# A change to a kernel

A Trainium2 kernel in raw Bass. Each change is traced through the code before it is run; then its result is given, and at the end why.

## The inputs

From the reference program:

~~~python
D_MODEL = 1024
BATCH = 1
SEQ = 256
DEPTH = 2
D_FF = 2816
FFN_HALF = 0.5
DN_HEAD_DIM = 128
DN_HEADS = D_MODEL // 128
DN_WIDTH = DN_HEADS * DN_HEAD_DIM
DN_CONV = 4
DN_CHUNK = 64
SB_HEAD_DIM = 128
SB_HEADS = D_MODEL // 128
SB_WIDTH = SB_HEADS * SB_HEAD_DIM
SB_BLOCK = 128
IN_SIZES = (3 * DN_WIDTH, DN_WIDTH, DN_HEADS, DN_HEADS, SB_WIDTH, SB_WIDTH, SB_WIDTH, D_MODEL, D_MODEL)
N_IN = 4 * DN_WIDTH + 2 * DN_HEADS + 3 * SB_WIDTH + 2 * D_MODEL
RMS_EPS = 1e-6
L2_EPS = 1e-6
GRID_W = 64
Q_BLOCK = 128
ROPE_THETA = 10000.0
EPS = 1e-6
MLA_HEADS = 6
MLA_NOPE = 64
MLA_ROPE = 32
MLA_V = 64
MLA_Q_RANK = 256
MLA_KV_RANK = 128
GQA_HEADS = 6
GQA_KV_HEADS = 2
GQA_DIM = 64
GMLP_GROUPS = 4
GMLP_DIM = 64
GMLP_CHUNK = 128
W_A = MLA_HEADS * MLA_V
W_B = GQA_HEADS * GQA_DIM
W_C = GMLP_GROUPS * GMLP_DIM
D_MIX = W_A + W_B + W_C
IN_SPLITS = (MLA_Q_RANK, MLA_KV_RANK, MLA_ROPE, W_B, GQA_KV_HEADS * GQA_DIM, GQA_KV_HEADS * GQA_DIM, 2 * W_C)
D_IN = 1568
MEM_HEADS = 4
def setup_inputs(seed=0):
    out = dict(first_inputs(seed))
    for name, value in second_inputs(seed + 1).items():
        if name != "x":
            out[name + "_2"] = value
    return out
def setup_inputs(seed=0):
    import zlib
    import numpy as np
    out = dict(_drawn_inputs(seed))
    spreads = {}
    factors = {'mla_q_norm_2': 3.368,
     'gqa_q_norm_2': 4.169,
     'gqa_k_norm_2': 4.681,
     'gmlp_v_norm_2': 3.744,
     'gmlp_b_s_2': 4.189,
     'mem_x_norm_2': 8.0,
     'mem_kv_norm_2': 8.0,
     'ffn_conv_b_2': 8.0}
    for name, (base, spread) in spreads.items():
        noise = np.random.default_rng([zlib.crc32(name.encode()), seed]).standard_normal(out[name].shape)
        drawn = base * np.exp(spread * noise) if base else spread * noise
        out[name] = __import__('jax').numpy.asarray(drawn.astype(out[name].dtype))
    for name, factor in factors.items():
        out[name] = (out[name] * factor).astype(out[name].dtype)
    return out
~~~

## The kernel

This version passes the check below. Parts that the changes do not touch are left out, as marked.

~~~python
from contextlib import ExitStack
from itertools import chain
import numpy as np
import concourse.bass as bass
from concourse import mybir
F32 = mybir.dt.float32
F32R = mybir.dt.float32r
ALU = mybir.AluOpType
ACT = mybir.ActivationFunctionType
AX_X = mybir.AxisListType.X
P = 128
D = 1024
S = 256
ST = S // P
KB = D // P
# ... lines 16 to 19 left out
RING = 3
UNIT = 2048
# ... lines 22 to 24 left out
H = P // 2
# ... lines 26 to 35 left out
MLA_H, GQA_H = 6, 6
MLA_DK, NOPE, ROPE = 96, 64, 32
MIX2_UNITS = 9 + 4 + 4 + 2 + 2
LAYER2_TURNS = (MIX2_UNITS + FFN_UNITS) // RING
# ... lines 40 to 49 stand in the diff
    _w += CONST_W.get(_name, 128)
CONST_TOTAL = _w
def constants():
    c = np.zeros((P, CONST_TOTAL), np.float32)
    def put(name, value):
        at, w = CONST_AT[name]
        c[:value.shape[0], at:at + value.shape[1]] = value
# ... lines 57 to 61 left out
    rot = np.zeros((P, P), np.float32)
    rot[np.arange(1, P, 2), np.arange(0, P, 2)] = -1.0
    rot[np.arange(0, P, 2), np.arange(1, P, 2)] = 1.0
    put("rot", rot)
    put("chunk", ((j // CHUNK == i // CHUNK) & (j <= i)).astype(np.float32))
    put("half", np.tile(np.eye(H, dtype=np.float32), (2, 1)))
# ... lines 68 to 71 left out
    before = (j < i).astype(np.float32)
# ... lines 73 to 75 left out
    def table(d_rot):
        t = np.arange(S, dtype=np.float32)
        row, col = np.floor(t / 64), t % 64
        n = d_rot // 4
        inv = (np.float32(10000.0) ** (-np.arange(n, dtype=np.float32) / np.float32(n))).astype(np.float32)
        ang = np.concatenate([row[:, None] * inv, col[:, None] * inv], axis=-1).astype(np.float32)
        return np.repeat(np.cos(ang), 2, axis=1).T.astype(np.float32), np.repeat(np.sin(ang), 2, axis=1).T.astype(np.float32)
# ... lines 83 to 88 stand in the diff
    put("scan", np.broadcast_to((np.arange(S) % CHUNK != 0).astype(np.float32), (P, S)))
    return c
class Steps:
    def __init__(self, names):
        self.names = list(names)
        assert len(set(self.names)) == len(self.names)
        self.count = len(self.names)
    def at(self, stage, name):
        return self.count * stage + (self.names.index(name) + 1)
class Own:
    def __init__(self, eng, sem):
        self.eng, self.sem, self.n = eng, sem, 0
    def restart(self):
        self.eng.sem_clear(self.sem)
        self.n = 0
    def link(self, ins):
        self.n += 1
        ins.then_inc(self.sem, 1)
        self.eng.wait_ge(self.sem, self.n)
# ... lines 108 to 111 left out
DELTA_PE = Steps(["turned"] + sum([[f"p{i}"] + (["eg"] if i == 2 else []) + [f"q{i}"] for i in range(LEVELS)], [])
                 + ["uw", "kv0", "ws1", "o", "osum"])
DELTA_ACT = Steps(["blocks", "uw", "query", "osq", "ors"])
DELTA_DVE = Steps(sum([[f"p{i}", f"y{i}"] + ([f"x{i}"] if i + 1 < LEVELS else []) for i in range(LEVELS)], [])
                  + ["qdec", "s0", "v1", "osq"])
PRE_ACT = Steps(["sq", "rs"])
SB_PE = Steps(["z", "tri", "pv"])
SB_ACT = Steps(["soft", "w", "o"])
SB_DVE = Steps(["nsp", "ex", "o"])
ROWS_ACT = Steps(["ln", "eg", "high"])
ROWS_DVE = Steps(["y", "g", "beg", "low", "cols"])
ROW_LOW = 32
def scores_order(n):
# ... lines 125 to 135 stand in the diff
ME_ORDER = [f"{kind}{b}" for kind in "stv" for b in range(ME_BATCHES)]
ME_PE = Steps(ME_ORDER)
ME_ACT = Steps([f"{kind}{b}" for kind in ("e", "pt", "oh") for b in range(ME_BATCHES)])
ME_DVE = Steps(["q0", "q1"] + [f"{kind}{b}" for kind in ("mx", "pn", "ol") for b in range(ME_BATCHES)])
# ... lines 140 to 178 left out
def mix1_unit(r):
    kind, c = MIX1_ORDER[r]
    n = 128 if kind in "ba" or (kind, int(c)) == ("gb", 3) else 256
    start = {"q": 0, "k": D, "v": 2 * D, "z": 3 * D, "b": B_COL, "a": A_COL, "sq": SB_COL, "sk": SB_COL + D,
             "sv": SB_COL + 2 * D, "ga": GA_COL, "gb": GB_COL, "wa": 0, "wb": 0, "wo": 0}[kind]
# ... lines 184 to 190 stand in the diff
def build_program(nc, a, const, out):
    ctx = ExitStack()
    with ctx:
        def sb(name, shape, dt=F32):
            return ctx.enter_context(nc.sbuf_tensor("sb_" + name, shape, dt))
        def sem(name):
            return ctx.enter_context(nc.semaphore(name))
        ps = ctx.enter_context(nc.psum_tensor("ps", [P, 8, 512], F32))
        raw = sb("raw", [P, RING, UNIT])
# ... lines 200 to 203 left out
        hT_h, hT_l = (hT_both[:, i] for i in range(2))
        o_h = sb("o_h", [P, KB, S], F32R)
        o_l = sb("o_l", [P, KB, S], F32R)
        qT = sb("qT", [P, KB, S])
        kT = sb("kT", [P, KB, S])
        vT = sb("vT", [P, KB, S])
        zT = sb("zT", [P, KB, S])
        tok = sb("tok", [P, ST, D])
        sq = sb("sq", [P, 2, 512])
        rs = sb("rs", [P, 2, 512])
        decay, attn, yinv = (sb(n, [P, 512]) for n in ("decay", "attn", "yinv"))
# ... lines 215 to 234 left out
        rstd = sb("rstd", [P, 8])
        row = sb("row", [P, S])
# ... lines 237 to 249 left out
        def cc(name):
            at, w = CONST_AT[name]
            return cst[:, at:at + w]
        def over(ap, n, axis=1):
            v = ap.unsqueeze(axis)
            shape = list(v.shape)
            shape[axis] = n
            return v.to_broadcast(shape)
        def halves(bank):
# ... lines 259 to 264 stand in the diff
        result = qT[:].rearrange("p (t k) n -> p t (k n)", t=ST)
        ident = cc("ident")
        cn_h, cn_l = hT_h[:, 0:3, :], hT_l[:, 0:3, :]
        gain_rows, gain_first = sb("gain_rows", [KB, P]), sb("gain_first", [P, KB])
        start_loaded, ident_loaded = sem("start_loaded"), sem("ident_loaded")
        gain_loaded, gain_turned, gain_ready = sem("gain_loaded"), sem("gain_turned"), sem("gain_ready")
        last_scaled, last_half = sem("last_scaled"), sem("last_half")
        x_loaded = [sem("x_loaded0"), sem("x_loaded1")]
# ... lines 273 to 278 stand in the diff
        rstd_ready, xn_ready, tr_ready, hh_ready, h_ready = (sem(n) for n in ("rstd_ready", "xn_ready", "tr_ready", "hh_ready", "h_ready"))
        x_ready = sem("x_ready")
        diag_ready, row_turned, row_ready = sem("diag_ready"), sem("row_turned"), sem("row_ready")
        exact_ready, exact_high, exact_low = sem("exact_ready"), sem("exact_high"), sem("exact_low")
        unit_scaled = sem("unit_scaled")
        half_done, memory_half, gate_scaled = sem("half_done"), sem("memory_half"), sem("gate_scaled")
        sil_ready, gate_used, up_used, act_ready = (sem(n) for n in ("sil_ready", "gate_used", "up_used", "act_ready"))
        bank_free = [sem("bank_free0"), sem("bank_free1")]
        rows_act, rows_dve, rows_pe = sem("rows_act"), sem("rows_dve"), sem("rows_pe")
        pre_pe, pre_act, pre_dve = sem("pre_pe"), sem("pre_act"), sem("pre_dve")
        fr_pe, fr_act, fr_dve = sem("front_pe"), sem("front_act"), sem("front_dve")
        out_done = sem("delta_out")
        dl_pe, dl_act, dl_dve = sem("delta_pe"), sem("delta_act"), sem("delta_dve")
        sb_pe, sb_act, sb_dve = sem("sb_pe"), sem("sb_act"), sem("sb_dve")
        gates_ready = sem("gates_ready")
        merged_ready = sem("merged_ready")
        m2_pe, m2_act, m2_dve = sem("m2_pe"), sem("m2_act"), sem("m2_dve")
        me_pe, me_act, me_dve = sem("me_pe"), sem("me_act"), sem("me_dve")
        mem_loaded, mem_rstd, mem_kv = sem("mem_loaded"), sem("mem_rstd"), sem("mem_kv")
        out_ready, out_stored = sem("out_ready"), sem("out_stored")
        act_own, dve_own = sem("act_own"), sem("dve_own")
# ... lines 300 to 314 left out
        def _(sp):
            def load(b, k, src, kk, n):
                slot = k % RING
                sp.wait_ge(lo_ready, RING * b + (k + 1))
                sp.sem_inc(loads_begun, 1)
                dst = raw[:, slot, 0:kk * n].rearrange("p (k n) -> p k n", k=kk)
                sp.dma_start(dst, src).then_inc(raw_loaded[slot], 16)
            def load_heads(b, k, src):
                slot = k % RING
                sp.wait_ge(lo_ready, RING * b + (k + 1))
                sp.sem_inc(loads_begun, 1)
                dst = raw[:, slot, 0:4 * 384].rearrange("p (k j h e) -> p k j h e", k=4, j=3, h=2)
                src = src.rearrange("o (k p) (h j e) -> p (o k) h j e", p=P, h=2, j=3)
                for h in range(2):
# ... lines 329 to 334 stand in the diff
                return of_layer(w, l)[:, bass.ds(r0, n), :].rearrange("o (k p) n -> p (o k) n", p=P)
            def ffn(w_in, w_out, l, b, between=None):
                gate = lambda k, c, bb=0: load(b + bb, k, cols(w_in, l, 256 * c, 256), 8, 256)
                up = lambda k, c, bb=0: load(b + bb, k, cols(w_in, l, DFF + 256 * c, 256), 8, 256)
# ... lines 339 to 345 left out
            def rest_of_constants():
                sp.dma_start(cst[:, 2 * P:CONST_TOTAL], const[:, 2 * P:CONST_TOTAL]).then_inc(start_loaded, 16)
            def next_vectors():
                sp.wait_ge(vec_taken, 1)
                layer1_vectors(sp, 1)
            x_rows = a["x"].rearrange("o (t p) d -> p (o t) d", p=P)
            for t in range(ST):
                sp.dma_start(x[:, t, :], x_rows[:, t, :]).then_inc(x_loaded[t], 16)
            sp.dma_start(cst[:, 0:2 * P], const[:, 0:2 * P]).then_inc(ident_loaded, 16)
            for l in range(DEPTH):
                b = LAYER1_TURNS * l
                ffn("ffn1_w_in", "ffn1_w_out", l, b, rest_of_constants if l == 0 else None)
                for r in range(MIX1_UNITS):
                    kind, _, c0, n = mix1_unit(r)
# ... lines 360 to 362 left out
            with sp.Fori(0, DEPTH) as l:
                sp.wait_ge(x_ready, updates(3 * l + (3 * DEPTH - 1)))
                sp.sem_inc(loads_begun, 1)
                sp.wait_ge(vec_taken, l + DEPTH)
                sp.wait_ge(zeroed, 1)
                sp.dma_start(memx, a["mem_2"].rearrange("o (t p) d -> p (o t) d", p=P)).then_inc(mem_loaded, 16)
                sp.dma_start(attn[:].rearrange("p (g q) -> p g q", g=4),
                             of_layer("gmlp_w_s_2", l).rearrange("o g p q -> p (o g) q")).then_inc(vec_loaded, 16)
                sp.dma_start(lmat[:, 0:S], of_layer("gmlp_v_norm_2", l).partition_broadcast(P).rearrange("p o n -> p (o n)")).then_inc(vec_loaded, 16)
                for at, name, n in ((V2_MIX, "mix_norm_2", 8), (V2_CQ, "mla_q_norm_2", 2), (V2_CKV, "mla_kv_norm_2", 1),
                                    (V2_ON, "out_norm_2", 8), (V2_MEMX, "mem_x_norm_2", 8), (V2_MEMKV, "mem_kv_norm_2", 8),
                                    (V2_FFN, "ffn_norm_2", 8), (V2_CB, "ffn_conv_b_2", 44)):
                    sp.dma_start(stage[at:at + n, 0, :], of_layer(name, l).rearrange("o (r n) -> (o r) n", n=P)).then_inc(vec_loaded, 16)
                for at, name in ((V2_GQ, "gqa_q_norm_2"), (V2_GK, "gqa_k_norm_2")):
                    for half in range(2):
                        sp.dma_start(stage[at:at + 1, 0, 64 * half:64 * half + 64], of_layer(name, l)).then_inc(vec_loaded, 16)
                sp.dma_start(stage[V2_BS:V2_BS + 4, 0, :], of_layer("gmlp_b_s_2", l).rearrange("o g p -> (o g) p")).then_inc(vec_loaded, 16)
                taps = of_layer("ffn_conv_w_2", l).rearrange("o j (r n) -> (o j) r n", n=P)
                for j in range(3):
# ... lines 382 to 388 stand in the diff
                        load(b, r, cols("w_in_2", l, c0, n), 8, n)
                load(b, 7, rows("mla_w_uq_2", l, 0, 256), 2, 576)
                load(b, 8, rows("mla_w_ukv_2", l, 0, 128), 1, 768)
                for m in range(4):
                    load(b, 9 + m, cols("mem_w_kv_2", l, 256 * m, 256), 8, 256)
# ... lines 394 to 400 left out
            sp.wait_ge(x_ready, updates(6 * DEPTH - 1))
            sp.dma_start(gain_row, a["final_norm_2"].partition_broadcast(P)).then_inc(start_loaded, 16)
            for t, c in ((0, slice(0, D)), (1, slice(D // 2, D))):
                sp.wait_ge(out_ready, t + 1)
                sp.dma_start(out.rearrange("o (t p) d -> p (o t) d", p=P)[:, t, c], result[:, t, c]).then_inc(out_stored, 16)
            sp.wait_ge(out_stored, 16 * (ST + 1))
        @block.gpsimd
        def _(pool):
            pool.sem_inc(lo_ready, RING)
            for u, width in enumerate(WIDTHS):
                if u == 0:
                    continue
                slot = u % RING
                pool.wait_ge(hi_ready, u + 1)
                if u < RING:
                    pool.wait_ge(lo_ready, RING + u)
# ... lines 417 to 422 left out
        def _(pe):
# ... lines 424 to 426 left out
            def weights(k, kk, n):
                slot = k % RING
                return [w[:, slot, 0:kk * n].rearrange("p (k n) -> p k n", k=kk) for w in (hi, lo)]
# ... lines 430 to 433 left out
            def product(dst, pairs, first=True, last=True):
                n = 0
                for (ah, al), (bh, bl) in pairs:
                    for s, m in ((ah, bh), (al, bh), (ah, bl)):
                        ins = mm(dst, s, m, start=first and n == 0, stop=last and n == 3 * len(pairs) - 1)
                        n += 1
                return ins
# ... lines 441 to 494 left out
            def unscaled_part(b, k, bank, q, k0, k1):
# ... lines 496 to 498 left out
                for t in range(ST):
                    tt_ = slice(t * P, (t + 1) * P)
# ... lines 501 to 636 left out
                def tile(buf, c, p):
                    i, t = probs[p]
                    return buf[:, 2 * c + i, t * P:(t + 1) * P]
# ... lines 640 to 752 left out
            def stick(l, c):
                g = NPAIR * l + c
                wa = lambda name: pe.wait_ge(sb_act, SB_ACT.at(g, name))
                wv = lambda name: pe.wait_ge(sb_dve, SB_DVE.at(g, name))
# ... lines 757 to 768 left out
                for i in range(2):
                    n0 = rsf[:, 384 * i:384 * i + S]
                    n1 = rsf[:, 384 * i + S:384 * (i + 1)]
# ... lines 772 to 860 left out
            def mixer2(l, b, q):
                wa = lambda name: pe.wait_ge(m2_act, M2_ACT.at(l, name))
                wv = lambda name: pe.wait_ge(m2_dve, M2_DVE.at(l, name))
                col = lambda v, k, c0, n: tuple(w[:, k, c0:c0 + n] for w in v)
# ... lines 865 to 874 left out
                pe.wait_ge(xn_ready, ST * 2 * l + ST)
                for g in range(2):
                    turn_memx(g)
                feature_part(b, 0, 0, q, 4, KB)
# ... lines 879 to 888 stand in the diff
                    arrived(b, u)
                    w = weights(u, 4, 384)
                    for j in range(3):
                        pairs = []
                        for c in range(4):
                            pairs.append((col(w, c, P * j, P), hb(4 * (u - 2) + c)))
# ... lines 895 to 906 stand in the diff
                wa("sq")
                flat = lambda v: v.rearrange("p k n -> p (k n)")
                mm(ps[:, 0, 0:S], cc("ones"), kT[:, 0, :], start=True, stop=False)
                mm(ps[:, 0, 0:S], cc("ones"), kT[:, 1, :], start=False, stop=True)
                mm(ps[:, 0, S:2 * S], cc("ones"), kT[:, 2, :], start=True, stop=True)
                mm(ps[:, 2, :], cc("halves"), flat(kT[:, 3:5, :]), start=True, stop=True)
                mm(ps[:, 3, :], cc("halves"), flat(kT[:, 5:7, :]), start=True, stop=True).then_inc(m2_pe, 1)
# ... lines 914 to 924 stand in the diff
                w = weights(7, 2, 576)
                QB, KBANK = (0, 1, 5), (4, 6, 7)
                for h in range(MLA_H):
# ... lines 928 to 934 stand in the diff
                    ins = product(ps[:, KBANK[h // 2], (h % 2) * S:(h % 2 + 1) * S], [(col(w, 0, P * h, P), (cn_h[:, 2, :], cn_l[:, 2, :]))])
                ins.then_inc(m2_pe, 1)
                wa("qa")
                for j in range(3):
# ... lines 939 to 944 stand in the diff
                    ins = product(ps[:, 2 + t, 0:384], [((cn_h[:, 2, tt_], cn_l[:, 2, tt_]), vals)])
                ins.then_inc(unit_done, 1)
                wa("kk")
                def turn_out(i):
# ... lines 949 to 970 left out
                def attention():
                    yield
                    for step in scores_order(M2_BATCHES):
                        kind, beta = step[0], int(step[1:])
                        bank = 2 * (beta % 2)
                        if kind == "s":
# ... lines 977 to 984 stand in the diff
                                    else:
                                        r = slice(64 * i, 64 * i + 64)
                                        left, right = qT[r, beta - 3, tt_], qT[r, 3, :]
                                    ins = mm(ps[:, bank + i, t * S:(t + 1) * S], left, right, start=True, stop=True)
                            ins.then_inc(m2_pe, 1)
                            if beta == 0:
                                wv("vn")
                                for t in range(ST):
                                    for g in range(4):
                                        c0 = t * S + g * 64
                                        ins = mm(ps[:, 6, c0:c0 + 64], plev[:, g * P:(g + 1) * P], yinv[:, c0:c0 + 64], start=True, stop=True)
                                ins.then_inc(m2_pe, 1)
                        elif kind == "t":
                            wa(f"e{beta}")
                            weights_out((sqf, rsf)[beta % 2], 4).then_inc(m2_pe, 1)
# ... lines 1000 to 1004 left out
                        else:
                            wa(f"pt{beta}")
                            buf = (qT[:, 4:8, :], zT[:, 0:4, :])[beta % 2]
                            for i in range(2):
                                for t in range(ST):
                                    dst = ps[:, bank, (i * ST + t) * 64:(i * ST + t + 1) * 64]
                                    for kt in range(ST):
                                        if beta < 3:
# ... lines 1013 to 1019 stand in the diff
                def mem_parts(r):
                    if r == 10:
                        wv("mix")
# ... lines 1023 to 1042 left out
            def memory(l, b, q):
                wa = lambda name: pe.wait_ge(me_act, ME_ACT.at(l, name))
                wv = lambda name: pe.wait_ge(me_dve, ME_DVE.at(l, name))
                n = 3 * l + (3 * DEPTH + 1)
                enter(3 * l + (3 * DEPTH + 1), n, q + 3, b, ((17, 6), (18, 7)), MEMORY_BANKS, MEMORY_ROW, 3, src=oT)
                for step in ME_ORDER:
# ... lines 1049 to 1063 left out
                    else:
                        wa(f"pt{beta}")
                        buf = (kT[:, 4:8, :], zT[:, 0:4, :])[beta % 2]
                        for i in range(2):
                            h = 2 * beta + i
                            for kt in range(ST):
                                val = mem_v[:, kt, h * P:(h + 1) * P]
                                ins = mm(ps[:, bank, i * S:(i + 1) * S], val, buf[:, i * ST + kt, :], start=kt == 0, stop=kt == ST - 1)
                        ins.then_inc(me_pe, 1)
                def out_part(m, t, c0, c1):
                    wh, wl = weights(19 + m, 4, 512)
                    tt_ = slice(t * P, (t + 1) * P)
# ... lines 1076 to 1101 left out
        def _(act):
# ... lines 1103 to 1105 left out
            def split(b, k, width=UNIT):
                slot = k % RING
# ... lines 1108 to 1419 left out
            def done(b, r):
                act.wait_ge(unit_done, RING * b + (r + RING + 1))
            def two_next(b, r):
                if r + 2 < MIX2_UNITS:
                    split(b, r + 2, MIX2_WIDTHS[r + 2])
            def mixer2(l, b, q):
                wp = lambda name: act.wait_ge(m2_pe, M2_PE.at(l, name))
# ... lines 1427 to 1436 stand in the diff
                fn(kT[:, 0:2, :], two(ps[:, 0, :]), ACT.Square)
# ... lines 1438 to 1462 stand in the diff
                done(b, 6)
                for dst, bank in ((xinv, 6), (yinv, 7)):
                    for t in range(ST):
                        ins = fn(dst[:, t * S:(t + 1) * S], ps[:, bank, t * S:(t + 1) * S], ACT.Gelu_apprx_tanh, scale=rstd[:, t:t + 1])
                sig(ins)
# ... lines 1468 to 1484 left out
                def mem_out(r):
# ... lines 1486 to 1488 left out
                    fn(dst, two(ps[:, 7 - m, :]), ACT.Copy).then_inc(mem_kv, 1)
                segs = ((0, 384), (384, 768), (768, D))
                spare = levels[:].rearrange("p (t k) n -> p t (k n)", t=ST)
                def segment(i):
                    c0, c1 = segs[i]
# ... lines 1494 to 1513 left out
            def attention(order, wp, wv, sig, scale, pts, bank, after, last=None):
                for step in order:
                    kind, beta = step[0], int(step[1:])
                    w = beta % 2
                    if kind == "s":
                        wv(f"mx{beta}")
                        pbuf = (sqf, rsf)[w]
                        for i in range(2 * ST):
                            ins = fn(pbuf[:, i * S:(i + 1) * S], ps[:, 2 * w + i // ST, (i % ST) * S:(i % ST + 1) * S], ACT.Exp,
                                     bias=negmax[:, w, i:i + 1], scale=scale(beta), accum_out=psum_p[:, w, i:i + 1])
# ... lines 1524 to 1532 left out
            def memory(l, b, n, q):
                wp = lambda name: act.wait_ge(me_pe, ME_PE.at(l, name))
                wv = lambda name: act.wait_ge(me_dve, ME_DVE.at(l, name))
                sig = lambda ins: ins.then_inc(me_act, 1)
# ... lines 1537 to 1548 left out
            def conv_ffn(l, b):
                F0, G0 = NCH * l + 2 * NCH * DEPTH, NCH * l
                def silu(j, dst):
                    act.wait_ge(gate_used, G0 + j + 1)
                    act.wait_ge(act_ready, F0 + j + 1)
                    fn(dst, decay[:].rearrange("p (k n) -> p k n", n=S), ACT.Silu).then_inc(sil_ready, 1)
# ... lines 1555 to 1572 left out
            for l in range(DEPTH):
                own.restart()
                b = LAYER2_TURNS * l + DEPTH * LAYER1_TURNS
                n, q = 3 * l + 3 * DEPTH, 5 * l + 3 * DEPTH
                split(b, 0)
                act.preload_act_table_set(LOGS)
                act.wait_ge(mem_loaded, 16 * l + 16)
# ... lines 1580 to 1585 stand in the diff
                    high_pair(q, g, gain2(V2_MIX), hT_h, AFTER_FFN_BANKS[g])
                act.wait_ge(heads_loaded[0], 80 * l + 80)
                two_next(b, 0)
                squares(n)
# ... lines 1590 to 1607 left out
            fn(result[:, 1, 0:D // 2], result[:, 1, 0:D // 2], ACT.Copy, scale=rstd[:, 1:2]).then_inc(last_half, 1)
# ... lines 1609 to 1611 left out
        def _(dve):
            own = Own(dve, dve_own)
            V = nc.vector
            tt, stt, ts = V.tensor_tensor, V.scalar_tensor_tensor, V.tensor_scalar
            def low_pair(q, g, gain, dst_h, dst_l, bank, at=0):
                dve.wait_ge(hh_ready, 4 * q + (g + 1))
                for i in range(2):
                    k = 2 * g + i
                    to = (k + at) % KB
# ... lines 1621 to 1623 left out
            def by_row(v):
                return tt(v, v, over(row[:], 2), ALU.mult)
# ... lines 1626 to 1894 left out
                own.link(V.tensor_tensor_scan(out=g_r[:, :], data0=cc("scan")[h8, :], data1=gates, initial=0.0, op0=ALU.mult, op1=ALU.add))
# ... lines 1896 to 1946 left out
            for l in range(DEPTH):
# ... lines 1948 to 1950 left out
                if l == 0:
                    dve.wait_ge(gain_turned, 1)
                    V.tensor_copy(gain_first[:, :], ps[:, 1, 0:KB]).then_inc(gain_ready, 1)
                    dve.wait_ge(gain_ready, 1)
                    for g in range(4):
# ... lines 1956 to 1958 left out
                        if g == 3:
                            ins.then_inc(lo_ready, 1)
# ... lines 1961 to 1976 left out
            def mixer2(l, b, q):
                wp = lambda name: dve.wait_ge(m2_pe, M2_PE.at(l, name))
                wa = lambda name: dve.wait_ge(m2_act, M2_ACT.at(l, name))
                me = lambda name: dve.wait_ge(m2_dve, M2_DVE.at(l, name))
                sig = lambda ins: ins.then_inc(m2_dve, 1)
                v2 = lambda c: vec2[:, c:c + 1]
                two = lambda v: v.rearrange("p (k n) -> p k n", n=S)
# ... lines 1984 to 2023 stand in the diff
                sig(ins)
                h = slice(0, 96)
                turned = tok[h].rearrange("p t (k n) -> p (t k) n", n=S)[:, 0:6, :]
                def rope(k0, k1):
                    own.link(tt(kT[h, k0:k1, :], kT[h, k0:k1, :], over(cc("cosa")[h, :], k1 - k0), ALU.mult))
# ... lines 2029 to 2047 left out
                def seg(i, t):
                    c0, c1 = ((0, 384), (384, 768), (768, D))[i]
# ... lines 2050 to 2054 left out
                for beta in range(M2_BATCHES):
# ... lines 2056 to 2069 left out
                    for i in range(2):
                        c0 = 64 * (2 * beta + i) if beta < 3 else 384 + 64 * (beta - 3 + 3 * i)
# ... lines 2072 to 2091 left out
            def memory(l, b, n, q):
                wp = lambda name: dve.wait_ge(me_pe, ME_PE.at(l, name))
                wa = lambda name: dve.wait_ge(me_act, ME_ACT.at(l, name))
                sig = lambda ins: ins.then_inc(me_dve, 1)
# ... lines 2096 to 2125 left out
            def conv_ffn(l, b):
                F0, G0 = NCH * l + 2 * NCH * DEPTH, NCH * l
                def convolve(dst, src, blk):
                    for i in range(2):
                        c0 = i * S
                        ins = ts(dst[:, c0:c0 + S], src[:, i, :], vcol(V2_TAP[1], blk, i), vcol(V2_CB, blk, i), ALU.mult, ALU.add)
                    own.link(ins)
                    for i in range(2):
                        c0 = i * S
# ... lines 2135 to 2137 left out
                    for i in range(2):
                        c0 = i * S
# ... lines 2140 to 2208 left out
~~~

## The check

Each version is built for the chip and then run in the instruction-level simulator with its race detector on. The run must end, and the outputs must be finite and agree with the reference within bounds. A version can fail by a data race, a semaphore race, a deadlock, NaN or inf, wrong values, a read of memory that it has not written, or a refusal by the build. The simulator fills memory that was never written with NaN and refuses most reads of bytes that still belong to an earlier tile. The race detector takes semaphore waits and drains, with what follows from them, as order. Queue order serves between TensorE's matmuls and transposes, except in the row-tile case below; on another engine it does not order a compute instruction's write after an earlier compute instruction's read, whatever the distance. It also counts as data races, when nothing orders them, two engines on one PSUM bank and 32-partition quadrant, reads included; two matmuls from different row tiles of one tiling mode into one bank and quadrant; and two Pool instructions in which different Q7 cores both read or both write the same 16 partitions, the cores being counted from each operand's start partition. A wait on an engine's compute instruction covers its earlier compute instructions. Most reads of SBUF or PSUM bytes last written under another tensor's name are refused, padding included.

## Change 1, to the kernel above

~~~diff
--- before.py
+++ after.py
@@ -40,10 +40,12 @@
 V2_MIX, V2_CQ, V2_CKV, V2_GQ, V2_GK, V2_ON, V2_MEMX, V2_MEMKV, V2_FFN, V2_CB, V2_BS = 0, 8, 10, 11, 12, 13, 21, 29, 37, 45, 89
 V2_TAP = (128, 128 + 44, 256)
 V2_LOADS = 18
-W2_COLS = [(0, 256), (256, 160), (416, 384), (416, 384), (800, 256), (1056, 256), (1312, 256)]
+W2_COLS = [(0, 256), None, (416, 384), (416, 384), None, (1056, 256), (1312, 256)]
+W2_PIECES = {1: ((256, P), (800, P)), 4: ((928, P), (384, ROPE))}
+GV = P + ROPE
 CONSTS = ["ident", "ones", "halves", "tri", "rot", "chunk", "half", "inv0", "inv1", "inv2", "inv3", "inv4", "inv5",
-          "sbneg", "sbadd", "cosa", "sina", "cosb", "sinb", "scan"]
-CONST_W = {**{f"inv{n}": 64 for n in range(6)}, "half": 64, "sbneg": 384, "sbadd": 384, "cosa": 256, "sina": 256, "cosb": 256, "sinb": 256, "scan": 256}
+          "sbneg", "sbadd", "cosa", "sina", "cosb", "sinb", "cosk", "sink", "scan"]
+CONST_W = {**{f"inv{n}": 64 for n in range(6)}, "half": 64, "cosk": 64, "sink": 64, "sbneg": 384, "sbadd": 384, "cosa": 256, "sina": 256, "cosb": 256, "sinb": 256, "scan": 256}
 CONST_AT, _w = {}, 0
 for _name in CONSTS:
     CONST_AT[_name] = (_w, CONST_W.get(_name, 128))
@@ -83,6 +85,9 @@
     ca, sa = table(ROPE)
     put("cosa", np.concatenate([np.ones((NOPE, S), np.float32), ca]))
     put("sina", np.concatenate([np.zeros((NOPE, S), np.float32), sa]))
+    by_token = lambda v: v.T.reshape(ST, P, ROPE).transpose(1, 0, 2).reshape(P, ST * ROPE)
+    put("cosk", by_token(ca))
+    put("sink", by_token(sa * np.tile([-1.0, 1.0], ROPE // 2)[:, None]).astype(np.float32))
     cb, sbb = table(64)
     put("cosb", np.concatenate([cb, cb]))
     put("sinb", np.concatenate([sbb, sbb]))
@@ -125,11 +130,11 @@
     return ["s0", "s1", "t0", "v0"] + sum([[f"t{i}"] + ([f"s{i + 1}"] if i + 1 < n else []) + [f"v{i}"] for i in range(1, n)], [])
 M2_BATCHES = 6
 M2_SEG_AFTER = 3
-M2_PE = Steps(["sums", "wst", "rope", "kup", "qrope", "qrope2", "s0", "mix"] + scores_order(M2_BATCHES)[1:])
+M2_PE = Steps(["sums", "wst", "kturn", "rope", "kup", "qrope", "qrope2", "s0", "mix"] + scores_order(M2_BATCHES)[1:])
 M2_ACT = Steps(["sq", "gv", "rs", "wst", "gelu", "vrs", "qa", "kk", "kv", "e0"]
                + sum([[f"pt{b}"] + ([f"e{b + 1}"] if b + 1 < M2_BATCHES else []) + (["seg2", "seg0"] if b == M2_SEG_AFTER else [])
                       for b in range(M2_BATCHES)], []) + ["seg1"])
-M2_DVE = Steps(["gn", "cn", "gr", "kpe", "vn", "qr", "qr1", "qr2", "mx0", "mix"]
+M2_DVE = Steps(["kr", "kpe", "gn", "cn", "gr", "vn", "qr", "qr1", "qr2", "mx0", "mix"]
                + sum([([f"mx{b + 1}"] if b + 1 < M2_BATCHES else []) + (["segs"] if b == M2_SEG_AFTER + 1 else []) + [f"o{b}"]
                       for b in range(M2_BATCHES)], []))
 ME_BATCHES = 2
@@ -184,7 +189,7 @@
     return kind, c, start + int(256 * c), n
 def mix1_width(r):
     return KB * mix1_unit(r)[3] if r < MIX1_UNITS else UNIT
-MIX2_WIDTHS = [2048, 1280, 1536, 1536, 2048, 2048, 2048, 1152, 768] + [UNIT] * 12
+MIX2_WIDTHS = [2048, 2048, 1536, 1536, 1280, 2048, 2048, 1152, 768] + [UNIT] * 12
 FFN_WIDTHS = [UNIT] * FFN_UNITS
 WIDTHS = (DEPTH * (FFN_WIDTHS + [mix1_width(r) for r in range(MIX1_UNITS)] + FFN_WIDTHS)
           + DEPTH * (MIX2_WIDTHS + FFN_WIDTHS))
@@ -259,6 +264,8 @@
             return ps[:, bank:bank + 2, 0:S]
         def in_one(bank):
             return ps[:, bank, :].rearrange("p (k n) -> p k n", n=S)
+        roots = tok[:].rearrange("p t (k n) -> p (t k) n", n=S)
+        key_rope = rs[:, 0, 0:ST * 96].rearrange("p (t n) -> p t n", t=ST)
         row_blocks = tuple(o[:, k, :] for o, k in ((o_h, 6), (o_h, 7)))
         row_parts = tuple(o[0:ROW_LOW + HEADS, :] for o in row_blocks)
         gain_row = vT[:, 0:4, :].rearrange("p k n -> p (k n)")
@@ -273,6 +280,7 @@
         loads_begun = sem("loads_begun")
         raw_loaded = [sem(f"raw_loaded{i}") for i in range(RING)]
         heads_loaded = [sem("heads_loaded0"), sem("heads_loaded1")]
+        pieces_loaded = sem("pieces_loaded")
         hi_ready, lo_ready, unit_done = sem("hi_ready"), sem("lo_ready"), sem("unit_done")
         vec_loaded, vec_taken, vec_ready = sem("vec_loaded"), sem("vec_taken"), sem("vec_ready")
         zeroed, eps_ready = sem("zeroed"), sem("eps_ready")
@@ -329,6 +337,14 @@
                     for j in range(3):
                         done = heads_loaded[k % 2] if h + j else raw_loaded[slot]
                         sp.dma_start(dst[:, :, j, h, :], src[:, :, h, j, :]).then_inc(done, 16)
+            def load_pieces(b, k, l):
+                slot = k % RING
+                sp.wait_ge(lo_ready, RING * b + (k + 1))
+                sp.sem_inc(loads_begun, 1)
+                (c0, n0), (c1, n1) = W2_PIECES[k]
+                dst = raw[:, slot, 0:KB * (n0 + n1)].rearrange("p (k n) -> p k n", k=KB)
+                sp.dma_start(dst[:, :, 0:n0], cols("w_in_2", l, c0, n0)).then_inc(raw_loaded[slot], 16)
+                sp.dma_start(dst[:, :, n0:n0 + n1], cols("w_in_2", l, c1, n1)).then_inc(pieces_loaded, 16)
             def cols(w, l, c0, n):
                 return of_layer(w, l)[:, :, bass.ds(c0, n)].rearrange("o (k p) n -> p (o k) n", p=P)
             def rows(w, l, r0, n):
@@ -382,7 +398,11 @@
                     dst = stage[44 * (j % 2):44 * (j % 2) + 44, 1 + j // 2, :]
                     sp.dma_start(dst, taps[j]).then_inc(vec_loaded, 16)
                 b = LAYER2_TURNS * l + DEPTH * LAYER1_TURNS
-                for r, (c0, n) in enumerate(W2_COLS):
+                for r in range(len(W2_COLS)):
+                    if r in W2_PIECES:
+                        load_pieces(b, r, l)
+                        continue
+                    c0, n = W2_COLS[r]
                     if r in (2, 3):
                         load_heads(b, r, of_layer("w_in_2", l)[:, 512 * (r - 2):512 * (r - 1), c0:c0 + n])
                     else:
@@ -879,10 +899,10 @@
                 for g in range(2, 4):
                     turn_memx(g)
                 arrived(b, 1)
-                w = weights(1, 8, 160)
+                w = weights(1, 8, 256)
                 hb = lambda c: (hT_h[:, c, :], hT_l[:, c, :])
                 product(ps[:, 1, 0:S], [(col(w, c, 0, P), hb(c)) for c in range(KB)])
-                product(ps[0:96, 1, S:2 * S], [(col(w, c, 64, 96), hb(c)) for c in range(KB)]).then_inc(unit_done, 1)
+                product(ps[:, 1, S:2 * S], [(col(w, c, P, P), hb(c)) for c in range(KB)]).then_inc(unit_done, 1)
                 pe.wait_ge(h_ready, 4 * q + 8)
                 turn_row(3 * l + 3 * DEPTH, MIX2_ROW)
                 for u in (2, 3):
@@ -895,12 +915,11 @@
                         ins = product(ps[:, 2 + j, 0:S], pairs, u == 2, u == 3)
                     ins.then_inc(unit_done, 1)
                 arrived(b, 4)
-                w = weights(4, 8, 256)
-                product(ps[:, 5, 0:S], [(col(w, c, 0, P), hb(c)) for c in range(KB)])
+                w = weights(4, 8, GV)
                 for t in range(ST):
                     tt_ = slice(t * P, (t + 1) * P)
-                    ins = product(ps[:, 5, S + t * P:S + (t + 1) * P],
-                                  [((hT_h[:, c, tt_], hT_l[:, c, tt_]), col(w, c, P, P)) for c in range(KB)])
+                    ins = product(ps[:, 5, t * GV:(t + 1) * GV],
+                                  [((hT_h[:, c, tt_], hT_l[:, c, tt_]), col(w, c, 0, GV)) for c in range(KB)])
                 ins.then_inc(unit_done, 1)
                 gmlp = lambda u: token_major(b, u, hT, lambda t: ps[:, u + 1, t * S:(t + 1) * S]).then_inc(unit_done, 1)
                 gmlp(5)
@@ -914,11 +933,14 @@
                 for g in range(4):
                     ins = nc.tensor.transpose(ps[:, 1, g * P:(g + 1) * P], attn[:, g * P:(g + 1) * P], ident)
                 ins.then_inc(m2_pe, 1)
+                wv("kr")
+                for t in range(ST):
+                    ins = nc.tensor.transpose(ps[0:96, 4, t * P:(t + 1) * P], key_rope[:, t, :], ident)
+                ins.then_inc(m2_pe, 1)
                 gmlp(6)
                 wv("gn")
                 mm(ps[:, 2, :], cc("rot"), flat(qT[:, 0:2, :]), start=True, stop=True)
-                mm(ps[:, 3, :], cc("rot"), flat(qT[:, 2:4, :]), start=True, stop=True)
-                mm(ps[0:96, 4, 0:S], cc("rot")[64:96, 0:96], zT[64:96, 3, :], start=True, stop=True).then_inc(m2_pe, 1)
+                mm(ps[:, 3, :], cc("rot"), flat(qT[:, 2:4, :]), start=True, stop=True).then_inc(m2_pe, 1)
                 wa("wst")
                 wv("cn")
                 arrived(b, 7)
@@ -928,7 +950,7 @@
                     ins = product(ps[0:96, QB[h // 2], (h % 2) * S:(h % 2 + 1) * S], [(col(w, c, 96 * h, 96), (cn_h[:, c, :], cn_l[:, c, :])) for c in range(2)])
                 ins.then_inc(unit_done, 1)
                 wa("gelu")
-                wv("gr")
+                wv("kpe")
                 arrived(b, 8)
                 w = weights(8, 1, 768)
                 for h in range(MLA_H):
@@ -939,6 +961,7 @@
                     ins = mm(ps[0:96, QB[j], :], cc("rot")[0:96, 0:96], flat(kT[0:96, 2 * j:2 * j + 2, :]), start=True, stop=True)
                     if j:
                         ins.then_inc(m2_pe, 1)
+                wv("gr")
                 for t in range(ST):
                     tt_ = slice(t * P, (t + 1) * P)
                     vals = tuple(v[:, 0, :].rearrange("p (h e) -> p h e", h=MLA_H)[:, :, NOPE:P] for v in w)
@@ -977,8 +1000,8 @@
                             if beta == 0:
                                 wa("kv")
                             wv(("qr", "qr1")[beta] if beta < 2 else f"o{beta - 2}")
-                            for i in range(2):
-                                for t in range(ST):
+                            for t in range(ST):
+                                for i in range(2):
                                     tt_ = slice(t * P, (t + 1) * P)
                                     if beta < 3:
                                         left, right = kT[0:96, 2 * beta + i, tt_], vT[0:96, 2 * beta + i, :]
@@ -1013,7 +1036,7 @@
                                             c0 = kt * 384 + 64 * (2 * beta + i)
                                             val = flat(zT[:, 4:7, :])[:, c0:c0 + 64]
                                         else:
-                                            val = decay[:, kt * P + 64 * i:kt * P + 64 * i + 64]
+                                            val = decay[:, kt * GV + 64 * i:kt * GV + 64 * i + 64]
                                         ins = mm(dst, buf[:, i * ST + kt, t * P:(t + 1) * P], val, start=kt == 0, stop=kt == ST - 1)
                             ins.then_inc(m2_pe, 1)
                         yield
@@ -1427,10 +1450,11 @@
                 wv = lambda name: act.wait_ge(m2_dve, M2_DVE.at(l, name))
                 sig = lambda ins: ins.then_inc(m2_act, 1)
                 two = lambda v: v.rearrange("p (k n) -> p k n", n=S)
-                scaled = lambda i: act.wait_ge(unit_scaled, 4 * l + i)
+                scaled = lambda i: act.wait_ge(unit_scaled, 3 * l + i)
                 act.wait_ge(heads_loaded[1], 80 * l + 80)
                 two_next(b, 1)
                 take_row(3 * l + 3 * DEPTH, MIX2_ROW)
+                act.wait_ge(pieces_loaded, 32 * l + 32)
                 two_next(b, 2)
                 scaled(1)
                 fn(zT[:, 0:2, :], two(ps[:, 0, :]), ACT.Copy)
@@ -1438,25 +1462,24 @@
                 scaled(2)
                 fn(zT[:, 2, :], ps[:, 1, 0:S], ACT.Copy)
                 fn(kT[:, 2, :], ps[:, 1, 0:S], ACT.Square)
-                fn(zT[64:96, 3, :], ps[64:96, 1, S:2 * S], ACT.Copy)
+                fn(qT[:, 3, :], ps[:, 1, S:2 * S], ACT.Copy)
+                fn(kT[:, 6, :], ps[:, 1, S:2 * S], ACT.Square)
                 two_next(b, 3)
                 scaled(3)
                 fn(qT[:, 0:3, :], ps[:, 2:5, 0:S], ACT.Copy)
-                fn(kT[:, 3:6, :], ps[:, 2:5, 0:S], ACT.Square)
+                sig(fn(kT[:, 3:6, :], ps[:, 2:5, 0:S], ACT.Square))
                 two_next(b, 4)
-                scaled(4)
-                fn(qT[:, 3, :], ps[:, 5, 0:S], ACT.Copy)
-                sig(fn(kT[:, 6, :], ps[:, 5, 0:S], ACT.Square))
+                done(b, 4)
                 for t in range(ST):
-                    ins = fn(decay[:, t * P:(t + 1) * P], ps[:, 5, S + t * P:S + (t + 1) * P], ACT.Copy, scale=rstd[:, t:t + 1])
+                    ins = fn(decay[:, t * GV:(t + 1) * GV], ps[:, 5, t * GV:(t + 1) * GV], ACT.Copy, scale=rstd[:, t:t + 1])
                 sig(ins)
                 two_next(b, 5)
                 wp("sums")
                 e1 = eps_t[:, 0:1]
-                fn(vT[:, 0, :], ps[:, 0, 0:S], ACT.Ln, bias=e1, scale=1.0 / 256)
-                fn(vT[:, 1, :], ps[:, 0, S:2 * S], ACT.Ln, bias=e1, scale=1.0 / 128)
-                own.link(fn(vT[:, 2:6, :], ps[:, 2:4, :].rearrange("p b (k n) -> p (b k) n", n=S), ACT.Ln, bias=e1, scale=1.0 / 64))
-                sig(fn(vT[:, 0:6, :], vT[:, 0:6, :], ACT.Exp, scale=-0.5))
+                fn(roots[:, 0, :], ps[:, 0, 0:S], ACT.Ln, bias=e1, scale=1.0 / 256)
+                fn(roots[:, 1, :], ps[:, 0, S:2 * S], ACT.Ln, bias=e1, scale=1.0 / 128)
+                own.link(fn(roots[:, 2:6, :], ps[:, 2:4, :].rearrange("p b (k n) -> p (b k) n", n=S), ACT.Ln, bias=e1, scale=1.0 / 64))
+                sig(fn(roots[:, 0:6, :], roots[:, 0:6, :], ACT.Exp, scale=-0.5))
                 wp("wst")
                 sig(fn(plev[:], ps[:, 1, :], ACT.Copy))
                 two_next(b, 6)
@@ -1580,6 +1603,7 @@
                 for t in range(ST):
                     own.link(fn((sqf, rsf)[t], memx[:, t, :], ACT.Square, accum_out=ss[:, 6 + t:7 + t]))
                     rsqrt(rstd[:, 6 + t:7 + t], ss[:, 6 + t:7 + t], 1.0 / D).then_inc(mem_rstd, 1)
+                act.wait_ge(pieces_loaded, 32 * l + 16)
                 split(b, 1, MIX2_WIDTHS[1])
                 act.wait_ge(vec_ready, l + (DEPTH + 1))
                 for g in range(4):
@@ -1984,40 +2008,39 @@
                 for g in range(4):
                     low_pair(q + 1, g, gain2(V2_MEMKV), o_h, o_l, MEMX_BANKS[g])
                 dve.wait_ge(row_ready, 3 * l + (3 * DEPTH + 1))
-                for u in (0, 1, 3, 4):
+                for u in (0, 1, 3):
                     dve.wait_ge(unit_done, RING * b + (u + RING + 1))
-                    if u == 0:
-                        ins = by_row(in_one(0))
-                    elif u == 1:
-                        tt(ps[64:96, 1, S:2 * S], ps[64:96, 1, S:2 * S], row[64:96, :], ALU.mult)
-                        ins = tt(ps[:, 1, 0:S], ps[:, 1, 0:S], row[:], ALU.mult)
-                    elif u == 3:
+                    if u == 3:
                         ins = tt(ps[:, 2:5, 0:S], ps[:, 2:5, 0:S], over(row[:], 3), ALU.mult)
                     else:
-                        ins = tt(ps[:, 5, 0:S], ps[:, 5, 0:S], row[:], ALU.mult)
+                        ins = by_row(in_one(u))
                     ins.then_inc(unit_scaled, 1)
+                wa("gv")
+                r = slice(64, 96)
+                keys, cosk, sink = (v.rearrange("p (t n) -> p t n", t=ST) for v in (decay[:, 0:ST * GV], cc("cosk"), cc("sink")))
+                keys, swapped = keys[:, :, P:GV], rs[:, 1, 0:ST * ROPE].rearrange("p (t n) -> p t n", t=ST)
+                for to, of in ((0, 1), (1, 0)):
+                    tt(swapped[:, :, to::2], keys[:, :, of::2], sink[:, :, to::2], ALU.mult)
+                own.link(tt(key_rope[:, :, 64:96], keys, cosk, ALU.mult))
+                sig(tt(key_rope[:, :, 64:96], key_rope[:, :, 64:96], swapped, ALU.add))
+                wp("kturn")
+                sig(V.tensor_copy(vT[r, 0:6, :], over(ps[r, 4, 0:S], 6)))
                 wa("rs")
                 for j in range(4):
-                    ins = stt(out=qT[:, j, :], in0=qT[:, j, :], scalar=v2(V2_GK if j == 3 else V2_GQ), in1=vT[:, 2 + j, :], op0=ALU.mult, op1=ALU.mult)
+                    ins = stt(out=qT[:, j, :], in0=qT[:, j, :], scalar=v2(V2_GK if j == 3 else V2_GQ), in1=roots[:, 2 + j, :], op0=ALU.mult, op1=ALU.mult)
                 sig(ins)
                 for k in range(3):
-                    ins = stt(out=zT[:, k, :], in0=zT[:, k, :], scalar=v2(V2_CQ + k), in1=vT[:, (0, 0, 1)[k], :], op0=ALU.mult, op1=ALU.mult)
+                    ins = stt(out=zT[:, k, :], in0=zT[:, k, :], scalar=v2(V2_CQ + k), in1=roots[:, (0, 0, 1)[k], :], op0=ALU.mult, op1=ALU.mult)
                 own.link(ins)
                 dve.wait_ge(unit_done, RING * b + (6 + RING + 1))
                 sig(halve(cn_h, cn_l, zT[:, 0:3, :]))
                 wp("rope")
                 me("gn")
                 wa("vrs")
-                r = slice(64, 96)
-                t1 = rs[r, 0, 0:S]
-                tt(t1, ps[r, 4, 0:S], cc("sina")[r, :], ALU.mult)
                 turned_g = (attn, mlev)
                 for i in range(2):
                     ins = tt(two(turned_g[i]), two(ps[:, 2 + i, :]), over(cc("sinb"), 2), ALU.mult)
                 sig(ins)
-                own.link(tt(zT[r, 3, :], zT[r, 3, :], cc("cosa")[r, :], ALU.mult))
-                own.link(tt(zT[r, 3, :], zT[r, 3, :], t1, ALU.add))
-                sig(V.tensor_copy(vT[r, 0:6, :], over(zT[r, 3, :], 6)))
                 for t in range(ST):
                     c = slice(t * S, (t + 1) * S)
                     ins = stt(out=yinv[:, c], in0=yinv[:, c], scalar=rstd[:, t:t + 1], in1=lmat[:, 0:S], op0=ALU.mult, op1=ALU.mult)
~~~

### Trace

1. The hunks in order.
- Constants: unit 1 becomes columns 256:384 plus 800:928, and unit 4 becomes 928:1056 plus 384:416. `GV` = 160, with tables `cosk` and `sink` of 64 columns each.
- `Steps`: PE gains "kturn"; DVE gains "kr" and moves "kpe" to the front.
- Widths: unit 1 is 2048, unit 4 is 1280.
- Views `roots` (tok) and `key_rope` (rs); semaphore `pieces_loaded`.
- SP: `load_pieces` and its loop.
- PE: bank 1 is full; bank 5 is 2×160, token-major; key transposes go to bank 4; the "gr" wait moves later; the score loops swap; PV reads decay with stride `GV`.
- ACT: three `unit_scaled` steps per layer, qT[:,3] and kT[:,6] from bank 1, decay by `GV`, roots in tok.
- DVE: three scalings, key rotation by token, copy into vT rows 64:96.

2. Columns and widths. The old units were (256,160) = 128 latent + 32 rope, and (800,256) = k 128 + v 128. New unit 1 is latent + k, 8·256 = 2048. New unit 4 is v + rope, 8·160 = 1280. Both match `MIX2_WIDTHS` and fit in `UNIT`. `raw` receives [P,8,128] twice, or 128 and 32 columns. Every column is written before the split.

3. Can a split see only the first piece? Unit 1 is split after `act.wait_ge(pieces_loaded, 32 * l + 16)`. Unit 4 is split by `two_next(b, 2)`, after `32 * l + 32`. The Pool's low half follows `hi_ready`, so it inherits the wait. Could unit 4's increment meet unit 1's wait? The unit 4 load waits `lo_ready` ≥ RING·b+5. Counting the initial 3, that means unit 1's low half is done, so its split and its wait are past. For l = 1 the values are 48 and 64, after 32 was already awaited. Each value has one source.

4. Step counts. PE signals sums, wst, kturn, rope (one increment, on the second matmul), kup, and the j = 1 and j = 2 turns: the list order. ACT: "sq" now sits on the kT[:,3:6] square, then gv, rs, wst. DVE: kr, kpe, gn, cn, gr, vn. `unit_scaled` rises for u = 0, 1, 3, and ACT waits 3l+1, 3l+2, 3l+3. All agree.

5. Deadlock around "kr"? PE finishes unit 4, unit 5, sums and wst, then `wv("kr")`. DVE needs `wa("gv")`; ACT needs `done(b, 4)`, which PE has already issued. DVE then waits kturn, which needs only kr. ACT's "rs" needs sums alone. No cycle closes.

6. Banks 1 and 5. Bank 1: both products span 128 rows, DVE scales `in_one(1)` after unit 1, and ACT reads after `scaled(2)`. PE rewrites bank 1 after `wa("sq")`, which covers those reads. Bank 5: 2·160 = 320 columns fit in 512. The second group's start comes after the first group has finished, so clearing the bits loses nothing; the Trainium skill's PSUM page says bits, not data, are cleared. ACT reads after `done(b, 4)`, and PE returns to bank 5 in unit 7 after `wa("wst")`, later than gv.

7. Bank 4. Unit 3's third output was read by ACT before "sq". Kturn writes rows 0:96, columns 0:256. DVE reads rows 64:96 after `wp("kturn")`. The next PE write is `KBANK[0]` = 4, after `wv("kpe")`. Closed on both sides.

8. Is key_rope[:, :, 0:64] ever written? The transposes read 96 columns, but only 64:96 are written here. ACT wrote `rsf` with a Square of memx for t = 1, the same tensor `rs`, earlier in this layer; that is finite. The junk lands in rows 0:64, which nothing reads. gv, then kr, order that write before the PE read.

9. `rs` was formerly touched by DVE only after "vrs". Does ACT's left-out vrs work, perhaps using rs as scratch, now collide? The gelu work follows `done(b, 6)`, and PE issues unit 6 after kturn, whose completion the later increment covers. Kturn in turn follows kr. Any ACT write from there on is ordered after the key_rope and swapped reads.

10. Rotation. `by_token` gives [128, 2·32], token t·128+p, matching decay's rows. Even output = x_even·cos − x_odd·sin, and odd output = x_odd·cos + x_even·sin, as `rot` has −1 at [odd, even]. The row scaling is replaced by `rstd[:, t:t + 1]` per token, the same factor. The link on the cosine product covers both swapped writes before the add. All operands start at partition 0, so the quadrants agree.

11. vT[64:96, 0:6]. The write now comes before "rs", but roots no longer live in vT. Earlier PE readers are covered by kturn, earlier ACT ones by gv. Scores read rows 64:96 after kup and kk; PE waits kpe earlier.

12. roots in tok. ACT writes after "sums", hence after every earlier PE read of tok. DVE reads after `wa("rs")`, and the `own.link(ins)` on the last zT product covers all those reads before DVE later writes `turned` in tok. If ACT writes tok after unit 7, PE's `wv("cn")` already orders it. Whether the left-out vrs lines use tok as scratch cannot be seen.

13. Moved "gr" wait. It guards banks 2 and 3, which DVE reads for turned_g. Between old and new position PE writes only banks 4, 6, 7 and 0, 1, 5. The next write to 2 and 3 is `ps[:, 2 + t, 0:384]`, after the new wait. Bank 6 and 7 reuse is guarded by `wa("gelu")`.

14. Removed DVE links. Two `own.link` calls after gr disappear. The attn and mlev writes carry the gr signal; their later read is in left-out lines after vn. The printed `rope` head links a product first, but the gqa combination is not printed.

15. Swapped score loops. With beta ≥ 3, i = 0 uses rows 0:64 into `bank`, and i = 1 uses rows 64:128 into `bank + 1`. Alternating them never puts two row tiles in one bank, and each output is a single closed matmul. The increment stays on i = 1, t = 1.

16. PV. decay[:, kt·160+64i : +64] reads v columns 0:128 for kt = 0, 1. The 320 columns fit in the 512. Apart from the input of `silu` in `conv_ffn`, which is all of decay, any other tenant of decay[:, 256:320] lies in unprinted lines. qT[:,3] and kT[:,6] are merely filled earlier, after `scaled(2)`; the sums see kT[:,5:7] complete at "sq".

17. Weighing. No printed line gives a fault. The riskiest new access is key_rope in rs, ordered by gv → kr → kturn → unit 6; next is roots in tok, closed by `own.link(ins)` and `wv("cn")` except for unseen ACT scratch use. The forecast is a pass, with a data race on tok, decay or attn as the main remaining risk.

Verdict before the run: it passes the check (chance of passing: 80 in 100).

### Result

The version passed the check. It also gave the right result on a Trainium2 chip.

## Why change 1 passed

A near version failed with a data race:

~~~text
RaceCondition: Single-core race (core 0)
WRITE(sb_vT) without proper synchronization with prior op WRITE(sb_vT) which is Activation instruction #753, but this WRITE is only synchronized with Activation instructions through #751.
Prior Instruction I-16565 : ACT Activation wait:S[m2_pe]>=1 out=[dt.float32@sb_vT_set:[[2048, 128], [1, 256]]] in=[dt.float32@ps_set:[[4096, 128], [1, 256]], dt.float32@sb_eps_set:[[2, 128], [1, 1]], 0.00390625, 0] func=ActivationFunctionType.Ln 
Current Instruction I-19075 : DVE TensorCopy wait:S[m2_pe]>=3 out=[dt.float32@sb_vT_set+131072:[[2048, 32], [1, 1536]]] in=[dt.float32@ps_set+264192:[[4096, 32], [0, 6], [1, 256]]]  update:S[m2_dve]++1
~~~

From that version to this one:

~~~diff
--- before.py
+++ after.py
@@ -265,4 +265,5 @@
         def in_one(bank):
             return ps[:, bank, :].rearrange("p (k n) -> p k n", n=S)
+        roots = tok[:].rearrange("p t (k n) -> p (t k) n", n=S)
         key_rope = rs[:, 0, 0:ST * 96].rearrange("p (t n) -> p t n", t=ST)
         row_blocks = tuple(o[:, k, :] for o, k in ((o_h, 6), (o_h, 7)))
@@ -1476,8 +1477,8 @@
                 wp("sums")
                 e1 = eps_t[:, 0:1]
-                fn(vT[:, 0, :], ps[:, 0, 0:S], ACT.Ln, bias=e1, scale=1.0 / 256)
-                fn(vT[:, 1, :], ps[:, 0, S:2 * S], ACT.Ln, bias=e1, scale=1.0 / 128)
-                own.link(fn(vT[:, 2:6, :], ps[:, 2:4, :].rearrange("p b (k n) -> p (b k) n", n=S), ACT.Ln, bias=e1, scale=1.0 / 64))
-                sig(fn(vT[:, 0:6, :], vT[:, 0:6, :], ACT.Exp, scale=-0.5))
+                fn(roots[:, 0, :], ps[:, 0, 0:S], ACT.Ln, bias=e1, scale=1.0 / 256)
+                fn(roots[:, 1, :], ps[:, 0, S:2 * S], ACT.Ln, bias=e1, scale=1.0 / 128)
+                own.link(fn(roots[:, 2:6, :], ps[:, 2:4, :].rearrange("p b (k n) -> p (b k) n", n=S), ACT.Ln, bias=e1, scale=1.0 / 64))
+                sig(fn(roots[:, 0:6, :], roots[:, 0:6, :], ACT.Exp, scale=-0.5))
                 wp("wst")
                 sig(fn(plev[:], ps[:, 1, :], ACT.Copy))
@@ -2027,8 +2028,8 @@
                 wa("rs")
                 for j in range(4):
-                    ins = stt(out=qT[:, j, :], in0=qT[:, j, :], scalar=v2(V2_GK if j == 3 else V2_GQ), in1=vT[:, 2 + j, :], op0=ALU.mult, op1=ALU.mult)
+                    ins = stt(out=qT[:, j, :], in0=qT[:, j, :], scalar=v2(V2_GK if j == 3 else V2_GQ), in1=roots[:, 2 + j, :], op0=ALU.mult, op1=ALU.mult)
                 sig(ins)
                 for k in range(3):
-                    ins = stt(out=zT[:, k, :], in0=zT[:, k, :], scalar=v2(V2_CQ + k), in1=vT[:, (0, 0, 1)[k], :], op0=ALU.mult, op1=ALU.mult)
+                    ins = stt(out=zT[:, k, :], in0=zT[:, k, :], scalar=v2(V2_CQ + k), in1=roots[:, (0, 0, 1)[k], :], op0=ALU.mult, op1=ALU.mult)
                 own.link(ins)
                 dve.wait_ge(unit_done, RING * b + (6 + RING + 1))
~~~

The riskiest spot is the copy `sig(V.tensor_copy(vT[r, 0:6, :], over(ps[r, 4, 0:S], 6)))`, which now runs before `wa("rs")`. Ahead of it the last ACT signal that DVE has waited for is `wa("gv")`, and the last PE one `wp("kturn")`. PE reaches kturn through `wv("kr")`, and kr itself needs only gv, so nothing in that chain covers what ACT does after gv.

In the near version ACT then put its roots in `vT`. The message names the pair. The prior is ACT #753, the Ln with scale 0.00390625 (1/256) on all 128 partitions of `vT[:, 0, :]`. The current one is the DVE copy waiting for `m2_pe` ≥ 3, at offset 131072 = 64·2048, so partitions 64 to 95. DVE was synchronized only through #751, likely the gv instruction. The deciding rule is the checker's: semaphore waits and drains, with what follows from them, make order.

Here `roots = tok[:]...` moves the Ln and Exp results out of `vT`, so ACT and DVE write different bytes. `wa("rs")` still precedes DVE's reads of `roots`, and the `own.link(ins)` after the `zT` products completes those reads before DVE goes on. Before change 1 the key copy came after `wa("rs")` and after all reads of the roots in `vT`, which protected the same bytes.

The trace in hindsight. The forecast was right. Step 11 decided it: the `vT` write comes before "rs", "but roots no longer live in vT". That is the pair the near run reports. Step 12 closed DVE's reads of the new home. Step 17 ranked `key_rope` as riskiest and `roots` next, and did not name the `vT` copy.

Recounted and agreeing: kturn is PE's third signal, bank 5 takes 2·160 = 320 columns, and `pieces_loaded` is awaited at 48 and 64 for l = 1.

Steps 12, 14 and 16 left open other users of `tok`, `attn`, `mlev` and `decay` in left-out lines; the pass settles these for the checker. Step 8 rested on `rsf` being part of `rs`, whose definition is not printed.

To carry over. When a write is moved ahead of a wait on another engine, list what that engine still writes to or reads from the same buffer after the last signal already waited for, and check that each such access has moved to other bytes or is covered by a semaphore chain.
